# Block of half-step feed-forward layers, causal attention and causal depthwise convolution

A Trainium2 kernel in Tile, and a series of changes to it. Each change is traced through the code, then its result is given.

The kernel runs a gated feed-forward layer, a mixing stage with 16-head causal attention beside a 31-tap depthwise convolution, and a second feed-forward layer over 256 tokens of width 1024. Each `gemm` streams weight pieces into `raw`, splits them into `hi` and `lo`, and adds three TensorE products per 128-row block of a piece into each of two `acc` PSUM tiles. Attention is a generator advanced between weight pieces, convolution is a queue of generators advanced by `pump`, and many transposes wait in `later` until `flush`. Most large activations share the `b8` tag, and PSUM is divided among the tags `acc`, `cv` and `tr`, one 2 KiB bank per tile. Tile derives the semaphores from the tile accesses, and `issue_after` adds ScalarE ordering around the gate Sigmoids and the Silus of `conv_act`.

## The inputs

The reference program's inputs, by name, type and shape:

~~~text
x: float32 [1, 256, 1024]
ffn1_norm: float32 [1, 1024]
ffn1_w_gate: float32 [1, 1024, 2816]
ffn1_w_up: float32 [1, 1024, 2816]
ffn1_w_down: float32 [1, 2816, 1024]
mix_norm: float32 [1, 1024]
w_in: float32 [1, 1024, 7168]
conv_dw: float32 [1, 31, 1024]
conv_dw_bias: float32 [1, 1024]
conv_ln_gain: float32 [1, 1024]
conv_ln_bias: float32 [1, 1024]
w_conv_proj: float32 [1, 1024, 1024]
q_norm: float32 [1, 64]
k_norm: float32 [1, 64]
w_attn_proj: float32 [1, 1024, 1024]
w_out: float32 [1, 1024, 1024]
ffn2_norm: float32 [1, 1024]
ffn2_w_gate: float32 [1, 1024, 2816]
ffn2_w_up: float32 [1, 1024, 2816]
ffn2_w_down: float32 [1, 2816, 1024]
~~~

## The kernel

This version passes the check below.

~~~python
from contextlib import nullcontext
import numpy as np
import concourse.bacc as bacc
import concourse.bass as bass
import concourse.tile as tile
from concourse import mybir
from concourse.bass_utils import run_bass_kernel_spmd
from concourse.masks import make_causal_mask, make_identity
F32 = mybir.dt.float32
F32R = mybir.dt.float32r
AF = mybir.ActivationFunctionType
ALU = mybir.AluOpType
AX = mybir.AxisListType
P = 128
S = 256
D = 1024
KD = D // P
FF = 2816
KF = FF // P
H = 16
HD = 64
TAPS = 31
EPS = 1e-6
NEG = -1e30
CH = 512
C_GM, C_G2, C_QN, C_KN = 0, 8, 16, 17
C_CB, C_LG, C_LB, C_DW = 18, 26, 34, 42
C_ALL = C_DW + KD * TAPS
KP = 2
RAW_BUFS, HI_BUFS, LO_BUFS = 5, 5, 5
B8_BUFS = 12
W_IN = [
    ("u", 0), ("u", 1), ("k", 0), ("q", 0), ("v", 0), ("u", 2), ("k", 1), ("q", 1), ("v", 1),
    ("u", 3), ("b", 0), ("b", 1), ("a", 0), ("a", 1),
]
SIDE = [0] * 5 + [0.75] * 4 + [0.95] * 5
NORM_AT = "a", 0
PUMP = 3.5, 4
POOL_LO = 1.0
WARM = 8
LATER = 2
class Build:
    def __init__(self, nc, tc, io, pools):
        self.nc, self.tc, self.io = nc, tc, io
        self.const, self.wp, self.b8p, self.tmp, self.ps = pools
        self.bg = []
        self.share = 0.0
        self.credit = 0.0
        self.side = 0.0
        self.anchor = None
        self.later = []
    def big(self, name, dt=F32):
        return self.b8p.tile([P, 2048], dt, tag="b8", name=name)
    def acc(self):
        return self.ps.tile([P, CH], F32, tag="acc", name="acc", bufs=3)
    def cv(self):
        return self.ps.tile([P, CH], F32, tag="cv", name="cv", bufs=2)
    def tr(self):
        return self.ps.tile([P, CH], F32, tag="tr", name="tr", bufs=3)
    def pump(self, n=1):
        self.credit += n
        with nullcontext():
            while self.credit >= 1 and self.bg:
                try:
                    next(self.bg[0])
                    self.credit -= 1
                except StopIteration:
                    self.bg.pop(0)
        if not self.bg:
            self.credit = 0
    def drain(self):
        while self.bg:
            self.pump(1000)
    def flush(self):
        todo, self.later = self.later, []
        for f in todo:
            f()
    def split(self, raw, hi, lo, pool_lo):
        nc = self.nc
        nc.scalar.copy(hi, raw)
        eng = nc.gpsimd if pool_lo else nc.vector
        ins = eng.tensor_tensor(lo, raw, hi.bitcast(F32), ALU.subtract)
        if not pool_lo:
            self.anchor = ins
    def gemm_first(self, x0, w0, rest, hT):
        nc = self.nc
        acc = [self.cv(), self.cv()]
        hTh, hTl = hT
        ah, al = self.parts(*hT)
        for k in range(KD):
            raw = self.wp.tile([P, KP * CH], F32, tag="raw", name="raw", bufs=RAW_BUFS)
            hi = self.wp.tile([P, KP * CH], F32R, tag="hi", name="hi", bufs=HI_BUFS)
            lo = self.wp.tile([P, KP * CH], F32R, tag="lo", name="lo", bufs=LO_BUFS)
            if k == 0:
                nc.sync.dma_start(x0, self.io["x0"])
                nc.sync.dma_start(raw[:, :CH], w0)
                xk = x0[:, KD:]
            else:
                self.last_dma = nc.sync.dma_start(raw[:, : CH + S], rest[:, k - 1, :])
                xk = raw[:, CH : CH + S]
            g = x0[:, k : k + 1]
            sl = slice(k * S, (k + 1) * S)
            nc.scalar.activation(hTh[:, sl], xk, AF.Copy, scale=g)
            nc.vector.scalar_tensor_tensor(
                hTl[:, sl], xk, g, hTh[:, sl].bitcast(F32), ALU.mult, ALU.subtract
            )
            self.split(raw[:, :CH], hi[:, :CH], lo[:, :CH], False)
            for t in range(2):
                o, st, sp = acc[t], k == 0, k == KD - 1
                nc.tensor.matmul(o, ah(k, t), hi[:, :CH], start=st, stop=False)
                nc.tensor.matmul(o, ah(k, t), lo[:, :CH], start=False, stop=False)
                nc.tensor.matmul(o, al(k, t), hi[:, :CH], start=False, stop=sp)
        return acc
    def gemm(self, w, c, n, kt, ah, al, pump=0, pool=0.0, split_k=None, side=None):
        nc = self.nc
        acc = [self.acc(), self.acc()]
        k0 = 0
        npiece = 0
        sizes = list(split_k) if split_k else []
        while sum(sizes) < kt:
            sizes.append(min(KP, kt - sum(sizes)))
        for kp in sizes:
            raw = self.wp.tile([P, KP * CH], F32, tag="raw", name="raw", bufs=RAW_BUFS)
            hi = self.wp.tile([P, KP * CH], F32R, tag="hi", name="hi", bufs=HI_BUFS)
            lo = self.wp.tile([P, KP * CH], F32R, tag="lo", name="lo", bufs=LO_BUFS)
            self.last_dma = nc.sync.dma_start(
                raw[:, : kp * n].rearrange("p (k n) -> p k n", n=n), w(c, k0, kp)
            )
            self.share += pool
            pool_lo = self.share >= 1.0
            if pool_lo:
                self.share -= 1.0
            self.split(raw[:, : kp * n], hi[:, : kp * n], lo[:, : kp * n], pool_lo)
            for t in range(2):
                o = acc[t][:, :n]
                for j in range(kp):
                    k = k0 + j
                    wh, wl = hi[:, j * n : (j + 1) * n], lo[:, j * n : (j + 1) * n]
                    st, sp = k == 0, k == kt - 1
                    nc.tensor.matmul(o, ah(k, t), wh, start=st, stop=False)
                    nc.tensor.matmul(o, ah(k, t), wl, start=False, stop=False)
                    nc.tensor.matmul(o, al(k, t), wh, start=False, stop=sp)
            k0 += kp
            npiece += 1
            if npiece == LATER:
                self.flush()
            if side is not None:
                self.side += side[1]
                while self.side >= 1:
                    self.side -= 1
                    next(side[0], None)
            self.pump(pump)
        return acc
    def rsqrt_mean(self, ss, n, width):
        nc = self.nc
        ms = self.tmp.tile([P, width], F32, tag=f"ms{width}", name="ms", bufs=2)
        nc.scalar.activation(ms, ss, AF.Copy, bias=EPS, scale=1.0 / n)
        r = self.tmp.tile([P, width], F32, tag=f"rs{width}", name="rs", bufs=4)
        nc.gpsimd.tensor_tensor(r, ms, self.neghalf[:, :width], ALU.pow)
        return r
    def sum_squares(self, x, ss, t, c):
        junk = self.tmp.tile([P, CH], F32, tag="junk", name="junk", bufs=2)
        self.nc.scalar.activation(
            junk, x[:, t * D + c * CH : t * D + (c + 1) * CH], AF.Square,
            accum_out=ss[:, c * 2 + t : c * 2 + t + 1],
        )
    def rms(self, ss):
        s2 = self.tmp.tile([P, 2], F32, tag="ss2", name="ss2", bufs=2)
        self.nc.vector.tensor_tensor(s2, ss[:, 0:2], ss[:, 2:4], ALU.add)
        return self.rsqrt_mean(s2, D, 2)
    def to_T(self, src, hi, lo, k0, n, gain=None):
        nc = self.nc
        for j in range(0, n, 2):
            ps = self.tr()
            for q in range(2):
                for t in range(2):
                    nc.tensor.transpose(
                        ps[:, q * S + t * P : q * S + (t + 1) * P], src(t, j + q), self.ident
                    )
            self.split_T(ps, hi, lo, k0 + j, 2, gain)
    def split_T(self, ps, hi, lo, k0, nk, gain):
        nc = self.nc
        if gain is None:
            h = hi[:, k0 * S : (k0 + nk) * S]
            ins = nc.scalar.copy(h, ps[:, : nk * S])
            nc.vector.tensor_tensor(
                lo[:, k0 * S : (k0 + nk) * S], ps[:, : nk * S], h.bitcast(F32), ALU.subtract
            )
            return ins
        for j in range(nk):
            g = self.cst[:, gain + k0 + j : gain + k0 + j + 1]
            h = hi[:, (k0 + j) * S : (k0 + j + 1) * S]
            p = ps[:, j * S : (j + 1) * S]
            nc.scalar.activation(h, p, AF.Copy, scale=g)
            nc.vector.scalar_tensor_tensor(
                lo[:, (k0 + j) * S : (k0 + j + 1) * S], p, g, h.bitcast(F32),
                ALU.mult, ALU.subtract,
            )
    @staticmethod
    def parts(hi, lo):
        def ap(x):
            if isinstance(x, list):
                return lambda k, t: x[k // 8][:, (k % 8) * S + t * P : (k % 8) * S + (t + 1) * P]
            return lambda k, t: x[:, k * S + t * P : k * S + (t + 1) * P]
        return ap(hi), ap(lo)
    def ffn(self, wgu, wd, hT, rstd_of, x, emit, tail=None, first=None):
        nc = self.nc
        ah, al = self.parts(*hT)
        aTh = [self.big(f"aTh{i}", F32R) for i in range(3)]
        aTl = [self.big(f"aTl{i}", F32R) for i in range(3)]
        c = 0
        widths = [CH] * (FF // CH) + ([FF % CH] if FF % CH else [])
        off = 0
        rstd = None
        for i, n in enumerate(widths):
            last = i == len(widths) - 1
            if not last:
                if first is not None and i == 0:
                    g = first()
                else:
                    g = self.gemm(wgu, c, n, KD, ah, al)
                c += 1
                u = None
                if rstd is None:
                    if first is not None:
                        u = self.gemm(wgu, c, n, KD, ah, al)
                    rstd = rstd_of()
                sg = []
                for t in range(2):
                    s = self.tmp.tile([P, CH], F32, tag="sg", name="sg", bufs=3)
                    nc.scalar.activation(
                        s[:, :n], g[t][:, :n], AF.Silu, scale=rstd[:, t : t + 1]
                    )
                    sg.append(s)
                if u is None:
                    u = self.gemm(wgu, c, n, KD, ah, al)
                c += 1
                up = [u[t][:, :n] for t in range(2)]
            else:
                g = self.gemm(wgu, c, 2 * n, KD, ah, al)
                c += 1
                sg = []
                for t in range(2):
                    s = self.tmp.tile([P, CH], F32, tag="sg", name="sg", bufs=3)
                    nc.scalar.activation(
                        s[:, :n], g[t][:, :n], AF.Silu, scale=rstd[:, t : t + 1]
                    )
                    sg.append(s)
                up = [g[t][:, n : 2 * n] for t in range(2)]
            av = []
            for t in range(2):
                a = self.tmp.tile([P, CH], F32, tag="av", name="av", bufs=3)
                nc.vector.scalar_tensor_tensor(
                    a[:, :n], up[t], rstd[:, t : t + 1], sg[t][:, :n], ALU.mult, ALU.mult
                )
                av.append(a)
            def transp(av=av, off=off, n=n):
                k = off // P
                self.to_T(
                    lambda t, q: av[t][:, q * P : (q + 1) * P],
                    aTh[k // 8], aTl[k // 8], k % 8, n // P,
                )
            self.later.append(transp)
            off += n
        dh, dl = self.parts(aTh, aTl)
        for c in range(D // CH):
            acc = self.gemm(wd, c, CH, KF, dh, dl)
            for t in range(2):
                emit(t, c, acc[t])
            if tail:
                tail(c)
    def residual_T(self, x_new, ss, hi, lo, gain):
        def transp(c):
            self.to_T(
                lambda t, q: x_new[:, t * D + c * CH + q * P : t * D + c * CH + (q + 1) * P],
                hi, lo, c * 4, 4, gain,
            )
            for t in range(2):
                self.sum_squares(x_new, ss, t, c)
        def tail(c):
            self.later.append(lambda: transp(c))
        return tail
    def conv(self, uT, i):
        nc = self.nc
        cst = self.cst
        acc = [self.cv()[:, :S], self.cv()[:, :S]]
        for j in range(TAPS - 1, -1, -1):
            sh = TAPS - 1 - j
            for q in range(2):
                c = 2 * i + q
                w = cst[:, C_DW + c * TAPS + j : C_DW + c * TAPS + j + 1]
                o = acc[q][:, sh:]
                u = uT[i][:, q * S : (q + 1) * S - sh]
                if sh == 0:
                    nc.scalar.activation(
                        o, u, AF.Identity, bias=cst[:, C_CB + c : C_CB + c + 1], scale=w
                    )
                else:
                    nc.vector.scalar_tensor_tensor(o, u, w, o, ALU.mult, ALU.add)
            yield 1
        for q in range(2):
            nc.scalar.copy(uT[i][:, q * S : (q + 1) * S], acc[q])
    def conv_norm(self, yT, ynat):
        nc = self.nc
        for t in range(2):
            for c0 in range(0, KD, 4):
                ps = self.tr()
                for q in range(4):
                    c = c0 + q
                    nc.tensor.transpose(
                        ps[:, q * P : (q + 1) * P],
                        yT[c // 2][:, (c % 2) * S + t * P : (c % 2) * S + (t + 1) * P],
                        self.ident,
                    )
                nc.scalar.copy(ynat[:, t * D + c0 * P : t * D + (c0 + 4) * P], ps)
                yield 1
            st = self.tmp.tile([P, 2, 6], F32, tag="bst", name="bst", bufs=2)
            for c in range(2):
                nc.vector.bn_stats(st[:, c, :], ynat[:, t * D + c * CH : t * D + (c + 1) * CH])
            mv = self.tmp.tile([P, 2], F32, tag="mv", name="mv", bufs=2)
            nc.vector.bn_aggr(mv, st)
            r = self.rsqrt_mean(mv[:, 1:2], 1, 1)
            yield 1
            for c in range(2):
                y = ynat[:, t * D + c * CH : t * D + (c + 1) * CH]
                nc.vector.tensor_scalar(y, y, mv[:, 0:1], r, ALU.subtract, ALU.mult)
            yield 1
    def conv_act(self, ynat, hi, lo, after):
        nc = self.nc
        cst = self.cst
        for c in range(0, KD, 2):
            ps = self.tr()
            for q in range(2):
                for t in range(2):
                    nc.tensor.transpose(
                        ps[:, q * S + t * P : q * S + (t + 1) * P],
                        ynat[:, t * D + (c + q) * P : t * D + (c + q + 1) * P], self.ident,
                    )
            z = self.tmp.tile([P, CH], F32, tag="junk", name="z", bufs=2)
            with self.tc.issue_after(after.ins):
                for q in range(2):
                    nc.scalar.activation(
                        z[:, q * S : (q + 1) * S], ps[:, q * S : (q + 1) * S], AF.Silu,
                        bias=cst[:, C_LB + c + q : C_LB + c + q + 1],
                        scale=cst[:, C_LG + c + q : C_LG + c + q + 1],
                    )
            h = hi[:, c * S : (c + 2) * S]
            nc.scalar.copy(h, z)
            nc.vector.tensor_tensor(lo[:, c * S : (c + 2) * S], z, h.bitcast(F32), ALU.subtract)
    def head_norm(self, acc, rstd, c, dst, gain, rq=None):
        nc = self.nc
        xs = []
        for t in range(2):
            r1 = rstd[:, t : t + 1]
            x = self.tmp.tile([P, CH], F32, tag="sg", name="hx", bufs=3)
            nc.scalar.activation(x, acc[t], AF.Copy, scale=r1)
            sq = self.tmp.tile([P, CH], F32, tag="junk", name="hsq", bufs=2)
            nc.scalar.activation(sq, acc[t], AF.Square, scale=r1)
            ss = self.tmp.tile([P, 8], F32, tag="hss", name="hss", bufs=2)
            nc.vector.tensor_reduce(
                ss, sq.rearrange("p (h d) -> p h d", d=HD), AX.X, ALU.add
            )
            if rq is not None:
                ms = self.tmp.tile([P, 8], F32, tag="ms8", name="ms", bufs=2)
                nc.scalar.activation(ms, ss, AF.Copy, bias=HD * EPS)
                nc.gpsimd.tensor_tensor(rq[:, :, t], ms, self.neghalf, ALU.pow)
                xs.append(x)
                continue
            r = self.rsqrt_mean(ss, HD, 8)
            xn = self.tmp.tile([P, CH], F32, tag="av", name="hxn", bufs=3)
            nc.vector.tensor_tensor(
                xn.rearrange("p (h d) -> p h d", d=HD),
                x.rearrange("p (h d) -> p h d", d=HD),
                r.unsqueeze(2).to_broadcast((P, 8, HD)), ALU.mult,
            )
            xs.append(xn)
        def transp():
            for j in range(0, 4, 2):
                ps = self.tr()
                for q in range(2):
                    for t in range(2):
                        nc.tensor.transpose(
                            ps[:, q * S + t * P : q * S + (t + 1) * P],
                            xs[t][:, (j + q) * P : (j + q + 1) * P], self.ident,
                        )
                k = c * 4 + j
                nc.scalar.activation(
                    dst[:, k * S : (k + 2) * S], ps, AF.Copy, scale=self.cst[:, gain : gain + 1]
                )
        self.later.append(transp)
    def attention(self, qT, kT, v, oh, ol, rq):
        nc = self.nc
        state = {}
        def blk(q, t):
            o = q * 3 * P + t * P
            return slice(o, o + (t + 1) * P)
        def score(b):
            ps = [self.tr(), self.tr()]
            for t in range(2):
                for q in range(2):
                    r = slice(q * HD, (q + 1) * HD)
                    nc.tensor.matmul(
                        ps[q][:, t * P : t * P + (t + 1) * P],
                        qT[r, b * S + t * P : b * S + (t + 1) * P],
                        kT[r, b * S : b * S + (t + 1) * P],
                        start=True, stop=True,
                    )
            pr = self.tmp.tile([P, 6 * P], F32, tag="pr", name="pr", bufs=2)
            mx = ps[0][:, 3 * P : 3 * P + 4]
            nb = self.tmp.tile([P, 4], F32, tag="nb", name="nb", bufs=2)
            sums = self.tmp.tile([P, 4], F32, tag="sums", name="sums", bufs=2)
            for t in range(2):
                for q in range(2):
                    i = q * 2 + t
                    nc.vector.tensor_tensor_reduce(
                        pr[:, blk(q, t)], ps[q][:, t * P : t * P + (t + 1) * P],
                        self.mask[:, (1 - t) * P :], 1.0, NEG,
                        ALU.add, ALU.max, mx[:, i : i + 1],
                    )
            f = rq[b // 4].rearrange("p h t -> p (h t)")[:, (b % 4) * 4 : (b % 4) * 4 + 4]
            self.anchor = nc.vector.scalar_tensor_tensor(
                nb, mx, -1.0, f, ALU.mult, ALU.mult
            )
            for q in range(2):
                for t in range(2):
                    i = q * 2 + t
                    nc.scalar.activation(
                        pr[:, blk(q, t)], pr[:, blk(q, t)], AF.Exp, bias=nb[:, i : i + 1],
                        scale=f[:, i : i + 1], accum_out=sums[:, i : i + 1],
                    )
            rs = self.tmp.tile([P, 4], F32, tag="rsum", name="rsum", bufs=2)
            nc.vector.reciprocal(rs, sums)
            for q in range(2):
                for t in range(2):
                    i = q * 2 + t
                    nc.scalar.activation(
                        pr[:, blk(q, t)], pr[:, blk(q, t)], AF.Copy, scale=rs[:, i : i + 1]
                    )
            state[b] = pr
        def flip(b):
            pr = state[b]
            pT = self.tmp.tile([P, 6 * P], F32, tag="pT", name="pT", bufs=2)
            for q in range(2):
                ps = self.tr()
                for i in range(3):
                    o = (q * 3 + i) * P
                    nc.tensor.transpose(
                        ps[:, i * P : (i + 1) * P], pr[:, o : o + P], self.ident
                    )
                nc.scalar.copy(pT[:, q * 3 * P : (q + 1) * 3 * P], ps[:, : 3 * P])
            state[b] = pT
        def value(b):
            pT = state.pop(b)
            ps = self.tr()
            for kt in range(2):
                for q in range(2):
                    h = b * 2 + q
                    o = q * 3 * P + kt * 2 * P
                    n = (2 - kt) * P
                    nc.tensor.matmul(
                        ps[q * HD : (q + 1) * HD, kt * P : S],
                        v[:, kt * D + h * HD : kt * D + (h + 1) * HD],
                        pT[:, o : o + n],
                        start=kt == 0, stop=kt == 1, skip_group_check=True,
                    )
            self.last_att = self.split_T(ps, oh, ol, b, 1, None)
        NB = H // 2
        for b in range(NB + 1):
            if b < NB:
                score(b)
                yield 1
            if b > 0:
                flip(b - 1)
                yield 1
                value(b - 1)
                yield 1
    def run(self):
        nc, tc, io = self.nc, self.tc, self.io
        cst = self.cst = self.const.tile([P, C_ALL], F32, name="cst")
        x = self.big("x")
        hTh, hTl = self.big("hTh", F32R), self.big("hTl", F32R)
        def w_of(name, kt, first=0):
            t = io[name]
            def f(c, k0, kp):
                base = (c - first) * P * kt * CH
                a = t[base : base + P * kt * CH].rearrange("(p k n) -> p k n", p=P, n=CH)
                return a[:, k0 : k0 + kp, :]
            return f
        warm = self.const.tile([P, 1], F32, name="warm")
        nc.vector.memset(warm, 0.0)
        nc.scalar.activation(warm, warm, AF.Silu)
        idle = self.const.tile([P, P], F32, name="idle")
        nc.vector.memset(idle, 0.0)
        wps = self.tr()
        for _ in range(WARM):
            nc.tensor.matmul(wps[:, :P], idle, idle, start=True, stop=True)
        x0 = self.const.tile([P, KD + S], F32, name="x0")
        self.neghalf = self.const.tile([P, 8], F32, name="neghalf")
        nc.gpsimd.memset(self.neghalf, -0.5)
        self.ident = self.const.tile([P, P], F32, name="ident")
        make_identity(nc, self.ident)
        self.mask = self.const.tile([P, 2 * P], F32, name="mask")
        nc.gpsimd.memset(self.mask, 0.0)
        make_causal_mask(nc, self.mask[:, P:], mask_val=NEG)
        def ss_tile(name):
            return self.tmp.tile([P, 4], F32, tag="ss", name=name, bufs=2)
        def first():
            return self.gemm_first(
                x0, io["w1f"][: P * CH].rearrange("(p n) -> p n", n=CH),
                io["w1f"][P * CH :].rearrange("(p k n) -> p k n", p=P, n=CH + S), (hTh, hTl),
            )
        ss0 = ss_tile("ss0")
        def rstd_x():
            with tc.issue_after(self.last_dma.ins):
                nc.sync.dma_start(
                    x.rearrange("p (t d) -> p t d", t=2),
                    io["x"].rearrange("(t p) d -> p t d", p=P),
                )
                nc.sync.dma_start(cst, io["cst"])
            for t in range(2):
                for c in range(2):
                    self.sum_squares(x, ss0, t, c)
            return self.rms(ss0)
        x1 = self.big("x1")
        h1h, h1l = self.big("h1h", F32R), self.big("h1l", F32R)
        ss1 = ss_tile("ss1")
        def emit_into(dst, src):
            def emit(t, c, acc):
                sl = slice(t * D + c * CH, t * D + (c + 1) * CH)
                nc.vector.scalar_tensor_tensor(
                    dst[:, sl], acc, 0.5, src[:, sl], ALU.mult, ALU.add
                )
            return emit
        self.ffn(
            w_of("w1gu", KD, first=1), w_of("w1d", KF), (hTh, hTl), rstd_x, x, emit_into(x1, x),
            self.residual_T(x1, ss1, h1h, h1l, C_GM), first=first,
        )
        w_in = w_of("w_in", KD)
        mh, ml = self.parts(h1h, h1l)
        uT = [self.const.tile([P, 2 * S], F32, name=f"uT{i}") for i in range(KD // 2)]
        rstd = None
        ynat = self.const.tile([P, 2 * D], F32, name="ynat")
        qT, kT, v = self.big("qT"), self.big("kT"), self.big("v")
        oh, ol = self.big("oh", F32R), self.big("ol", F32R)
        rq = [self.const.tile([P, 8, 2], F32, name=f"rq{c}") for c in range(2)]
        att = self.attention(qT, kT, v, oh, ol, rq)
        gates = []
        def conv_in(i, ba):
            un = []
            for t in range(2):
                s = self.tmp.tile([P, CH], F32, tag="sg", name="sb", bufs=3)
                nc.scalar.activation(
                    s[:, :S], ba[t][:, :S], AF.Sigmoid, scale=rstd[:, t : t + 1]
                )
                u = self.tmp.tile([P, CH], F32, tag="av", name="un", bufs=3)
                nc.vector.scalar_tensor_tensor(
                    u[:, :S], ba[t][:, S:], rstd[:, t : t + 1], s[:, :S], ALU.mult, ALU.mult
                )
                un.append(u)
            def transp():
                ps = self.tr()
                for q in range(2):
                    for t in range(2):
                        nc.tensor.transpose(
                            ps[:, q * S + t * P : q * S + (t + 1) * P],
                            un[t][:, q * P : (q + 1) * P], self.ident,
                        )
                nc.scalar.copy(uT[i], ps)
                self.bg.append(self.conv(uT, i))
            self.later.append(transp)
        def scaled(dst, c, acc):
            for t in range(2):
                nc.scalar.activation(
                    dst[:, t * D + c * CH : t * D + (c + 1) * CH], acc[t], AF.Copy,
                    scale=rstd[:, t : t + 1],
                )
        for cn, (what, c) in enumerate(W_IN):
            if (what, c) == NORM_AT:
                self.bg.append(self.conv_norm(uT, ynat))
            acc = self.gemm(
                w_in, cn, CH, KD, mh, ml, pump=PUMP[0], pool=POOL_LO if cn else 0,
                side=(att, SIDE[cn]),
            )
            if rstd is None:
                rstd = self.rms(ss1)
            if what == "u":
                conv_in(c, acc)
            elif what == "k":
                self.head_norm(acc, rstd, c, kT, C_KN)
            elif what == "q":
                self.head_norm(acc, rstd, c, qT, C_QN, rq[c])
            elif what == "v":
                scaled(v, c, acc)
            else:
                if c == 0:
                    gates.append(self.big(f"gate_{what}"))
                scaled(gates[-1], c, acc)
        for _ in att:
            pass
        u2h, u2l = self.big("u2h", F32R), self.big("u2l", F32R)
        gb, ga = gates
        ph, pl = self.parts(oh, ol)
        wb = w_of("w_attn", KD)
        with tc.issue_after(self.last_att.ins):
            for g in (gb, ga):
                for i in range(4):
                    sl = slice(i * CH, (i + 1) * CH)
                    last = nc.scalar.activation(g[:, sl], g[:, sl], AF.Sigmoid)
        for c in range(2):
            acc = self.gemm(wb, c, CH, KD, ph, pl, pump=PUMP[1], pool=POOL_LO)
            if c:
                self.drain()
                self.conv_act(ynat, u2h, u2l, last)
            for t in range(2):
                sl = slice(t * D + c * CH, t * D + (c + 1) * CH)
                nc.vector.tensor_tensor(gb[:, sl], acc[t], gb[:, sl], ALU.mult)
        mTh, mTl = self.big("mTh", F32R), self.big("mTl", F32R)
        ph, pl = self.parts(u2h, u2l)
        wa = w_of("w_conv", KD)
        for c in range(2):
            acc = self.gemm(wa, c, CH, KD, ph, pl)
            for t in range(2):
                sl = slice(t * D + c * CH, t * D + (c + 1) * CH)
                nc.vector.tensor_tensor(ga[:, sl], acc[t], ga[:, sl], ALU.mult)
                nc.vector.tensor_tensor(gb[:, sl], ga[:, sl], gb[:, sl], ALU.add)
            def transp(c=c):
                self.to_T(
                    lambda t, q: gb[:, t * D + c * CH + q * P : t * D + c * CH + (q + 1) * P],
                    mTh, mTl, c * 4, 4,
                )
            self.later.append(transp)
        x2 = self.big("x2")
        h2h, h2l = self.big("h2h", F32R), self.big("h2l", F32R)
        ss2 = ss_tile("ss2t")
        tail = self.residual_T(x2, ss2, h2h, h2l, C_G2)
        ph, pl = self.parts(mTh, mTl)
        wo = w_of("w_out", KD)
        for c in range(2):
            acc = self.gemm(wo, c, CH, KD, ph, pl)
            for t in range(2):
                sl = slice(t * D + c * CH, t * D + (c + 1) * CH)
                nc.vector.tensor_tensor(x2[:, sl], acc[t], x1[:, sl], ALU.add)
            tail(c)
        out = io["out"]
        def emit_out(t, c, acc):
            sl = slice(t * D + c * CH, t * D + (c + 1) * CH)
            o = self.tmp.tile([P, CH], F32, tag="sg", name="ot", bufs=3)
            for i in range(2):
                h = slice(i * S, (i + 1) * S)
                xs = x2[:, t * D + c * CH + i * S : t * D + c * CH + (i + 1) * S]
                nc.vector.scalar_tensor_tensor(o[:, h], acc[:, h], 0.5, xs, ALU.mult, ALU.add)
                nc.sync.dma_start(
                    out[t * P : (t + 1) * P, c * CH + i * S : c * CH + (i + 1) * S], o[:, h]
                )
        self.ffn(
            w_of("w2gu", KD), w_of("w2d", KF), (h2h, h2l), lambda: self.rms(ss2), x2, emit_out
        )
def _pack(cols, kt):
    return np.concatenate(
        [c.reshape(kt, P, c.shape[1]).transpose(1, 0, 2).reshape(-1) for c in cols]
    )
def _chunks(w):
    return [w[:, i : i + CH] for i in range(0, w.shape[1], CH)]
def _gate_up(g, u):
    cols = []
    for i in range(0, FF - FF % CH, CH):
        cols += [g[:, i : i + CH], u[:, i : i + CH]]
    r = FF - FF % CH
    cols.append(np.concatenate([g[:, r:], u[:, r:]], axis=1))
    return _pack(cols, KD)
def kernel(x, ffn1_norm, ffn1_w_gate, ffn1_w_up, ffn1_w_down, mix_norm, w_in,
           conv_dw, conv_dw_bias, conv_ln_gain, conv_ln_bias, w_conv_proj,
           q_norm, k_norm, w_attn_proj, w_out,
           ffn2_norm, ffn2_w_gate, ffn2_w_up, ffn2_w_down):
    x2d = np.asarray(x).reshape(S, D)
    def feat(v):
        return np.asarray(v).reshape(KD, P).T
    def head(v):
        return np.concatenate([np.asarray(v).reshape(HD)] * 2)[:, None]
    dw = np.asarray(conv_dw)[0].reshape(TAPS, KD, P).transpose(2, 1, 0).reshape(P, KD * TAPS)
    cst = np.ascontiguousarray(np.concatenate(
        [feat(mix_norm), feat(ffn2_norm), head(q_norm), head(k_norm),
         feat(conv_dw_bias), feat(conv_ln_gain), feat(conv_ln_bias), dw], axis=1))
    xT = np.ascontiguousarray(x2d.T.reshape(KD, P, S).transpose(1, 0, 2))
    gu1 = _gate_up(np.asarray(ffn1_w_gate)[0], np.asarray(ffn1_w_up)[0])
    w1 = gu1[: P * KD * CH].reshape(P, KD, CH)
    first = np.concatenate([w1[:, 1:], xT[:, 1:]], axis=2)
    wi = np.asarray(w_in)[0]
    sec = [wi[:, i * D : (i + 1) * D] for i in range(7)]
    ca, cb, q, k, v, ga, gb = [_chunks(s) for s in sec]
    ba = [
        np.concatenate([c[i // 2][:, h : h + S] for c in (cb, ca)], axis=1)
        for i in range(4) for h in [(i % 2) * S]
    ]
    sections = {"u": ba, "k": k, "q": q, "v": v, "a": ga, "b": gb}
    order = [sections[what][c] for what, c in W_IN]
    data = {
        "x": np.ascontiguousarray(x2d),
        "x0": np.ascontiguousarray(np.concatenate([feat(ffn1_norm), xT[:, 0]], axis=1)),
        "w1f": np.concatenate([w1[:, 0].reshape(-1), first.reshape(-1)]),
        "cst": cst,
        "w1gu": gu1[P * KD * CH :],
        "w1d": _pack(_chunks(np.asarray(ffn1_w_down)[0]), KF),
        "w_in": _pack(order, KD),
        "w_conv": _pack(_chunks(np.asarray(w_conv_proj)[0]), KD),
        "w_attn": _pack(_chunks(np.asarray(w_attn_proj)[0]), KD),
        "w_out": _pack(_chunks(np.asarray(w_out)[0]), KD),
        "w2gu": _gate_up(np.asarray(ffn2_w_gate)[0], np.asarray(ffn2_w_up)[0]),
        "w2d": _pack(_chunks(np.asarray(ffn2_w_down)[0]), KF),
    }
    nc = bacc.Bacc("TRN2", target_bir_lowering=False, num_devices=1)
    io = {n: nc.dram_tensor(n, a.shape, F32, kind="ExternalInput").ap() for n, a in data.items()}
    io["out"] = nc.dram_tensor("out", (S, D), F32, kind="ExternalOutput").ap()
    with tile.TileContext(nc, schedule_with_timeline_sim=True) as tc:
        with (
            tc.tile_pool(name="const", bufs=1) as const,
            tc.tile_pool(name="wp", bufs=1) as wp,
            tc.tile_pool(name="b8p", bufs=B8_BUFS) as b8p,
            tc.tile_pool(name="tmp", bufs=2) as tmp,
            tc.tile_pool(name="ps", bufs=1, space=bass.MemoryType.PSUM) as ps,
        ):
            Build(nc, tc, io, (const, wp, b8p, tmp, ps)).run()
    res = run_bass_kernel_spmd(nc, [data], core_ids=[0])
    return res.results[0]["out"].reshape(1, S, D)
~~~

## The check

Each version is built for the chip and then run in the instruction-level simulator with its race detector on. The run must end, and the outputs must be finite and agree with the reference within bounds. A version can fail by a data race (a PSUM bank conflict among them), a semaphore race, a deadlock, NaN or inf, wrong values, a read of memory that it has not written, or a refusal by the build. The simulator fills memory that was never written with NaN and refuses most reads of bytes that still belong to an earlier tile. Tile gives a tile its slot at its first write; tiles of one tag take their slots in the order in which the code first writes them, while other ready work may be reordered; a deadlock over slots is found when the kernel is built.

## Change 1, to the kernel above

This one passes the check and is taken as given; a later change starts from it.

~~~diff
--- before.py
+++ after.py
@@ -339,7 +339,7 @@
             z = self.tmp.tile([P, CH], F32, tag="junk", name="z", bufs=2)
             with self.tc.issue_after(after.ins):
                 for q in range(2):
-                    nc.scalar.activation(
+                    last = nc.scalar.activation(
                         z[:, q * S : (q + 1) * S], ps[:, q * S : (q + 1) * S], AF.Silu,
                         bias=cst[:, C_LB + c + q : C_LB + c + q + 1],
                         scale=cst[:, C_LG + c + q : C_LG + c + q + 1],
~~~

## Change 2, to the kernel above

~~~diff
--- before.py
+++ after.py
@@ -395,18 +395,19 @@
             o = q * 3 * P + t * P
             return slice(o, o + (t + 1) * P)
         def score(b):
-            ps = [self.tr(), self.tr()]
-            for t in range(2):
+            ps = []
+            for t in range(2):
+                ps.append(self.tr())
                 for q in range(2):
                     r = slice(q * HD, (q + 1) * HD)
                     nc.tensor.matmul(
-                        ps[q][:, t * P : t * P + (t + 1) * P],
+                        ps[t][:, q * (t + 1) * P : (q + 1) * (t + 1) * P],
                         qT[r, b * S + t * P : b * S + (t + 1) * P],
                         kT[r, b * S : b * S + (t + 1) * P],
                         start=True, stop=True,
                     )
             pr = self.tmp.tile([P, 6 * P], F32, tag="pr", name="pr", bufs=2)
-            mx = ps[0][:, 3 * P : 3 * P + 4]
+            mx = ps[0][:, 2 * P : 2 * P + 4]
             nb = self.tmp.tile([P, 4], F32, tag="nb", name="nb", bufs=2)
             sums = self.tmp.tile([P, 4], F32, tag="sums", name="sums", bufs=2)
             for t in range(2):
~~~

The change groups the score blocks in PSUM by query tile `t` instead of by head `q`, and moves `mx` to column `2 * P` of `ps[0]`. Two things are to be checked: whether matmuls of both heads, on different row halves of `qT` and `kT`, may share one bank, and whether each `tensor_tensor_reduce` reads the columns holding its own block, clear of `mx`.

With `r = slice(q * HD, (q + 1) * HD)` the operands from `qT` and `kT` start at partition 0 for `q` = 0 and at 64 for `q` = 1, so the two heads are two row tiles of 64 rows. A `tr` tile of 512 float32 fills one bank. At `b` = 0, `t` = 0 the first matmul writes `ps[0][:, 0:128]` and the next writes `ps[0][:, 128:256]`, both on partitions 0-127.

The Trainium skill's TensorE page has matmuls on distinct row groups run concurrently, starting about 4 ns apart, and its PSUM page forbids two row tiles to write one bank and quadrant at once. Disjoint columns do not help. Both matmuls sit on TensorE with no wait between them, so the two writes race.

The reduction still reads `ps[q][:, t * P : t * P + (t + 1) * P]`. For `q` = 0, `t` = 1 that is columns 128:384 of `ps[0]`: head 1's block, then unwritten columns around `mx`. This second fault comes later, because reductions need the matmuls first.

Verdict: it fails with a data race.

Result: the version failed with a data race.

~~~text
PsumBankConflict: PSUM bank conflict (core 0): PE WRITE(tr_2197) and the earlier PE WRITE(tr_2197) both use PSUM bank 2, partitions 0-31, and nothing orders them: the earlier instruction is PE instruction #1149 and engine PE is only synchronized with PE instructions through #1118. PSUM collision: two Tensor Engine matmuls from different row tiles (stationary operands at SBUF partitions 0 and 64, tiling mode 64x128) write the same PSUM bank quadrant (partitions 0-127 and 0-127) without ordering. The PE array runs different row tiles of one tiling mode concurrently; on trn2 this is NRT error 1004 (PSUM_COLLISION) at 4 or more fp32 columns per matmul and silently wrong sums at 1-2 columns. Order the two with a semaphore wait, or put them on different banks. (neuron-cc's scheduler fences such pairs, in a pass concourse does not run; Tile serializes the accesses to each PSUM bank.)
[cut]
~~~

## Change 3, on top of change 1

~~~diff
--- before.py
+++ after.py
@@ -347,6 +347,7 @@
             h = hi[:, c * S : (c + 2) * S]
             nc.scalar.copy(h, z)
             nc.vector.tensor_tensor(lo[:, c * S : (c + 2) * S], z, h.bitcast(F32), ALU.subtract)
+        return last
     def head_norm(self, acc, rstd, c, dst, gain, rq=None):
         nc = self.nc
         xs = []
@@ -601,16 +602,18 @@
         gb, ga = gates
         ph, pl = self.parts(oh, ol)
         wb = w_of("w_attn", KD)
-        with tc.issue_after(self.last_att.ins):
-            for g in (gb, ga):
+        def sigmoid(g, after):
+            with tc.issue_after(after.ins):
                 for i in range(4):
                     sl = slice(i * CH, (i + 1) * CH)
                     last = nc.scalar.activation(g[:, sl], g[:, sl], AF.Sigmoid)
+            return last
+        last = sigmoid(gb, self.last_att)
         for c in range(2):
-            acc = self.gemm(wb, c, CH, KD, ph, pl, pump=PUMP[1], pool=POOL_LO)
             if c:
                 self.drain()
-                self.conv_act(ynat, u2h, u2l, last)
+                sigmoid(ga, self.conv_act(ynat, u2h, u2l, last))
+            acc = self.gemm(wb, c, CH, KD, ph, pl, pump=PUMP[1], pool=POOL_LO)
             for t in range(2):
                 sl = slice(t * D + c * CH, t * D + (c + 1) * CH)
                 nc.vector.tensor_tensor(gb[:, sl], acc[t], gb[:, sl], ALU.mult)
~~~

The change moves `drain` and `conv_act` ahead of the second `w_attn` gemm and issues the Sigmoids of `ga` after the last Silu of `conv_act`. Two things are to be checked: whether `u2h`, `u2l` and the `tr` tiles can get slots at this earlier point, and whether the `issue_after` edges form no cycle and every read of `ga` follows its Sigmoid.

After the first feed-forward layer, `hTh`, `hTl`, `x`, three `aTh` and three `aTl` have had their last readers, while `x1`, `h1h` and `h1l` keep three of the 12 `b8` slots. The nine freed slots serve `kT`, `qT`, `v`, `oh`, `ol`, two gates, `u2h` and `u2l`, which is nine. The last two therefore need neither `oh` nor `ol` released before the second `w_attn` gemm. `drain` finishes any `conv` or `conv_norm` generator still queued, so `ynat` is complete. `conv_act` takes four `tr` tiles, each read by its own Silus before the rotation over three slots returns to it.

On ScalarE the edges run from the four `gb` Sigmoids back to `self.last_att`, from the Silus to the last `gb` Sigmoid, and from the `ga` Sigmoids to the Silu that `return last` hands back, at `c` = 6, `q` = 1. Each edge points to an instruction traced earlier, so no cycle forms. The first other reader of `ga` is the `ALU.mult` in the `w_conv` loop, traced after the Sigmoids; Tile's read-after-write tracking orders it.

Verdict: it passes the check.

Result: the version passed the check.

## Change 4, to the kernel above

~~~diff
--- before.py
+++ after.py
@@ -54,9 +54,11 @@
     def acc(self):
         return self.ps.tile([P, CH], F32, tag="acc", name="acc", bufs=3)
     def cv(self):
-        return self.ps.tile([P, CH], F32, tag="cv", name="cv", bufs=2)
+        return self.ps.tile([P, CH], F32, tag="cv", name="cv", bufs=1)
     def tr(self):
-        return self.ps.tile([P, CH], F32, tag="tr", name="tr", bufs=3)
+        return self.ps.tile([P, CH], F32, tag="tr", name="tr", bufs=2)
+    def tr2(self):
+        return self.ps.tile([P, 2 * CH], F32, tag="tr2", name="tr2", bufs=1)
     def pump(self, n=1):
         self.credit += n
         with nullcontext():
@@ -84,7 +86,7 @@
             self.anchor = ins
     def gemm_first(self, x0, w0, rest, hT):
         nc = self.nc
-        acc = [self.cv(), self.cv()]
+        acc = [self.cv(), self.tr()]
         hTh, hTl = hT
         ah, al = self.parts(*hT)
         for k in range(KD):
~~~

The change cuts the `cv` tag to one buffer and `tr` to two, adds an uncalled `tr2`, and gives `gemm_first` one accumulator from each tag. Two things are to be checked: whether the `tr` tile held by `gemm_first` leaves enough slots for other `tr` users, and whether the two `cv` tiles that `conv` keeps live together can both get a slot.

The `tr` tiles are first written in code order: `wps`, then `acc[1]` of `gemm_first`, then the transposes of `to_T`. `wps` has no reader and is released after its matmuls. `acc[1]` is last read by the Silu for `t` = 1, traced before the first `transp` joins `later`, so its release needs no later `tr` tile. The most held together is the pair in `score`, first written back to back, and two slots serve it. `flip`, `value`, `to_T`, `conv_norm`, `conv_act` and the `transp` of `head_norm` and of `conv_in` each work on one tile at a time. Banks come to 3 + 1 + 2 = 6 of 8; `tr2` is never called.

In `conv`, `acc[0]` receives one Identity activation and 30 `scalar_tensor_tensor` updates from `uT[i]` columns 0:256, then is copied back there. `acc[1]` does the same on columns 256:512. Neither chain reads or writes anything of the other, so the printed interleaving binds nothing. The first chain can run through its copy and free the one `cv` slot, and `acc[1]` then makes its first write. The next `conv` follows in the same way.

Verdict: it passes the check.

Result: the version passed the check.

## Change 5, on top of change 3

~~~diff
--- before.py
+++ after.py
@@ -28,7 +28,7 @@
 C_ALL = C_DW + KD * TAPS
 KP = 2
 RAW_BUFS, HI_BUFS, LO_BUFS = 5, 5, 5
-B8_BUFS = 12
+B8_BUFS = 14
 W_IN = [
     ("u", 0), ("u", 1), ("k", 0), ("q", 0), ("v", 0), ("u", 2), ("k", 1), ("q", 1), ("v", 1),
     ("u", 3), ("b", 0), ("b", 1), ("a", 0), ("a", 1),
~~~

The change raises `B8_BUFS` from 12 to 14, giving the `b8` tag two more slots of 2048 float32 values per partition. Two things are to be checked: whether the pools `const`, `wp`, `b8p` and `tmp` together fit in the usable SBUF of a partition, and whether every `big` tile keeps its slot until its last reader under the new rotation.

A `big` tile is 2048 float32, 8 KiB per partition, so `b8p` with 14 slots takes 112 KiB. `wp` has the tags `raw`, `hi` and `lo`, five slots each of `KP * CH` = 1024 float32, which is 15 x 4 KiB = 60 KiB. In `const`, `ynat` takes 8 KiB and the four `uT` tiles together take 8 KiB, and `cst`, `x0`, `mask`, `ident`, `idle` and the small tiles bring it past 20 KiB. These three pools take more than 192 KiB.

The Trainium skill's SBUF page gives about 208 KiB usable per partition once the descriptor scratch is set aside, which leaves under 16 KiB. `tmp` is entered next. Its `junk` tag needs 2 x 2 KiB, `sg` and `av` 3 x 2 KiB each, `pr` and `pT` 2 x 3 KiB each: 28 KiB before any statistics tile. The pool cannot be placed.

As for rotation, two more slots only postpone reuse, and since Tile's release of a tile depends on all its accessors, no `big` tile would lose its slot before its last reader with either count. The space for `tmp` decides, and the build stops there.

Verdict: the build refuses it.

Result: the version was refused by the build.

~~~text
ValueError: Not enough space for pool "tmp" with 29.125 kb per partition, max_allocated=0 in MemoryType.SB. There was 15.46875 kb per partition left
  Pool allocated at kernel.py:722
  line 719, in kernel: tc.tile_pool(name="const", bufs=1) as const,
~~~
